# A change to a kernel

A Trainium2 kernel in raw Bass. Each change is traced through the code before it is run; then its result is given, and at the end why.

## The inputs

From the reference program:

~~~python
D_MODEL = 1024
BATCH = 1
SEQ = 256
DEPTH = 1
CHUNK = 64
ATTN_HEADS = 8
ATTN_KV_HEADS = 2
HEAD_DIM = 64
ATTN_WIDTH = ATTN_HEADS * HEAD_DIM
KV_WIDTH = ATTN_KV_HEADS * HEAD_DIM
ATTN_SCALE = HEAD_DIM ** -0.5
IDX_HEADS = 4
IDX_DIM = 64
IDX_ROPE_DIM = 32
IDX_SCALE = (IDX_HEADS ** -0.5) * (IDX_DIM ** -0.5)
IDX_TOPK_MAX = 256
QUERY_BLOCK = 128
POOL_GROUPS = 4
POOL_WINDOWS = (2, 4, 8, 16)
POOL_WIDTH = 512
POOL_GROUP_DIM = POOL_WIDTH // POOL_GROUPS
N_EXPERTS = 32
TOP_K = 4
EXPERT_DIM = D_MODEL
SWIGLU_ALPHA = 1.702
SWIGLU_LIMIT = 7.0
EXPERT_BLOCK = 256
ROPE_THETA = 10000.0
NORM_EPS = 1e-6
IN_SPLITS = (ATTN_WIDTH, KV_WIDTH, KV_WIDTH, IDX_HEADS * IDX_DIM, IDX_DIM, IDX_HEADS, POOL_WIDTH, D_MODEL, D_MODEL)
IN_WIDTH = ATTN_WIDTH + 2 * KV_WIDTH + IDX_HEADS * IDX_DIM + IDX_DIM + IDX_HEADS + POOL_WIDTH + 2 * D_MODEL
kernel_name = "hybrid_dsa_pool_moe_block"
_drawn_inputs = setup_inputs
def setup_inputs(seed: int = 0) -> dict:
    key = jax.random.key(seed)
    ks = jax.random.split(key, 24)
    L = DEPTH
    def normal(k, shape, scale):
        return jax.random.normal(k, shape, jnp.float32) * scale
    x = normal(ks[0], (BATCH, SEQ, D_MODEL), 1.0)
    offsets = jax.random.randint(ks[1], (BATCH, 1), 0, 16, dtype=jnp.int32) * CHUNK
    positions = jnp.arange(SEQ, dtype=jnp.int32)[None, :] + offsets
    return {
        "x": x,
        "positions": positions,
        "norm1_g": 1.0 + normal(ks[2], (L, D_MODEL), 0.05),
        "w_in": normal(ks[3], (L, D_MODEL, IN_WIDTH), D_MODEL ** -0.5),
        "q_norm_g": 1.0 + normal(ks[4], (L, HEAD_DIM), 0.05),
        "k_norm_g": 1.0 + normal(ks[5], (L, HEAD_DIM), 0.05),
        "idx_k_norm_g": 1.0 + normal(ks[6], (L, IDX_DIM), 0.05),
        "idx_k_norm_b": normal(ks[7], (L, IDX_DIM), 0.05),
        "w_branch_attn": normal(ks[8], (L, ATTN_WIDTH, D_MODEL), ATTN_WIDTH ** -0.5),
        "pool_mix_w": normal(ks[9], (L, POOL_GROUPS, POOL_GROUP_DIM, POOL_GROUP_DIM), POOL_GROUP_DIM ** -0.5),
        "pool_scale": 1.0 + normal(ks[10], (L, POOL_WIDTH), 0.05),
        "w_branch_pool": normal(ks[11], (L, POOL_WIDTH, D_MODEL), POOL_WIDTH ** -0.5),
        "w_out": normal(ks[12], (L, D_MODEL, D_MODEL), D_MODEL ** -0.5),
        "norm2_g": 1.0 + normal(ks[13], (L, D_MODEL), 0.05),
        "router_w": normal(ks[14], (L, D_MODEL, N_EXPERTS), D_MODEL ** -0.5),
        "router_b": normal(ks[15], (L, N_EXPERTS), 0.01),
        "w_gate_up": normal(ks[16], (L, N_EXPERTS, D_MODEL, 2 * EXPERT_DIM), D_MODEL ** -0.5),
        "b_gate_up": normal(ks[17], (L, N_EXPERTS, 2 * EXPERT_DIM), 0.02),
        "w_down": normal(ks[18], (L, N_EXPERTS, EXPERT_DIM, D_MODEL), EXPERT_DIM ** -0.5),
        "b_down": normal(ks[19], (L, N_EXPERTS, D_MODEL), 0.02),
    }
def setup_inputs(seed=0):
    import zlib
    import numpy as np
    out = dict(_drawn_inputs(seed))
    spreads = {}
    factors = {'q_norm_g': 2.762, 'b_gate_up': 5.549, 'b_down': 6.459}
    for name, (base, spread) in spreads.items():
        noise = np.random.default_rng([zlib.crc32(name.encode()), seed]).standard_normal(out[name].shape)
        drawn = base * np.exp(spread * noise) if base else spread * noise
        out[name] = __import__('jax').numpy.asarray(drawn.astype(out[name].dtype))
    for name, factor in factors.items():
        out[name] = (out[name] * factor).astype(out[name].dtype)
    return out
~~~

## The kernel

This version passes the check below. Parts that the changes do not touch are left out, as marked.

~~~python
import concourse.bass as bass
from concourse import mybir
from contextlib import ExitStack
P = 128
SEQ = 256
D = 1024
NB = SEQ // P
KC = D // P
HEADS, KV, HD = 8, 2, 64
IH, ID, IROPE = 4, 64, 32
CHUNK = 64
N_SEL = 64
# ... lines 13 to 17 left out
BANK = 512
# ... lines 19 to 32 left out
HALVES = 12
# ... lines 34 to 36 left out
HW = 2048
# ... lines 38 to 49 left out
def block_kernel(nc, x_d, pos_d, w_in, w_a, w_b, w_out, mix_d, router_d, w_gu, w_dn, b_dn,
# ... lines 51 to 56 left out
    with ctx:
        def sb(name, width, dt=f32, parts=P):
            return ctx.enter_context(nc.sbuf_tensor(name, [parts, width], dt))
        def sem(name):
            return ctx.enter_context(nc.semaphore(name))
        def v3(ap, a):
            return ap.rearrange("p (a n) -> p a n", a=a)
# ... lines 64 to 70 left out
        half = [slot[s // 2][:, HW * (s % 2):HW * (s % 2) + HW] for s in range(HALVES)]
# ... lines 72 to 81 left out
        hT_t, siga_t, sigp_t = (scr[:, HW * j:HW * j + HW] for j in range(3))
# ... lines 83 to 95 left out
        small = sb("small", 256)
# ... lines 97 to 114 left out
        qq, pool = v3(q_t[:, :], NB), v3(pool_t[:, :], NB)
# ... lines 116 to 120 left out
        s1, s2, s3, s4 = (v3(t, 4) for t in (pooledT_t[:, 0:512], pooledT_t[:, 512:1024], attnT_t[:, 0:512], attnT_t[:, 512:1024]))
        a11, a12, a21, a22 = hT[:, 0:4, 0:P], hT[:, 4:8, 0:P], hT[:, 0:4, P:2 * P], hT[:, 4:8, P:2 * P]
        gate_w = [[half[8], half[10], half[9], half[11]], [half[0], half[2], half[1], half[3]]]
        gate_t = [[xn_t[:, :], ptb[:, 0:HW]], [half[4], half[5]]]
        wo = [v3(slot[5][:, :], 4), v3(slot[2][:, :], 4)]
        out_w = [wo[0][:, :, 0:512], wo[0][:, :, 512:1024], wo[1][:, :, 0:512], wo[1][:, :, 512:1024]]
        out_t1, out_s1, out_u = v3(xn_t[:, :], 4), v3(sigp_t[:, 0:512], 4), sigp_t[:, 512:1024]
        stack, lgT = invf, sigp_t[:, 0:P]
# ... lines 129 to 134 stand in the diff
        mixw = v3(mixw_t[:, :], GROUPS)
        relu = v3(rel, 4)
# ... lines 137 to 143 left out
        cos_t, sin_t = small[:, 0:64], small[:, 64:128]
# ... lines 145 to 154 left out
        bank = [ctx.enter_context(nc.psum_tensor(f"bank{j}", [P, BANK], f32)) for j in range(8)]
        PAIR = [(0, 1), (2, 3), (4, 5), (0, 1), (4, 5), (0, 1), (2, 3), (4, 5)]
        GATE_BANKS = [[bank[j] for j in (2, 3, 4, 5)], [bank[j] for j in (0, 1, 2, 3)]]
        TB = [bank[6], bank[7]]
        SUM = [[bank[4], bank[0]], [bank[5], bank[1]]]
        GB, DB, TU, XY, SB = bank[0:2], bank[2], [bank[3], bank[6]], bank[4:6], bank[7]
        unit_in = [sem(f"unit_in{s}") for s in range(HALVES)]
        unit_used = [sem(f"unit_used{s}") for s in range(HALVES)]
# ... lines 163 to 170 stand in the diff
        dn_in = [sem(f"dn_in{j}") for j in range(DN_SLOTS)]
        dn_used = [sem(f"dn_used{j}") for j in range(DN_SLOTS)]
# ... lines 173 to 181 left out
        job_ready, job_read = sem("job_ready"), sem("job_read")
# ... lines 183 to 230 left out
        BJ_WB = 4
        X2 = ((1, 2), (4, 3))
        def short_read(eng, n):
            eng.wait_ge(t_read[0], (n + 1) // 2)
            eng.wait_ge(t_read[1], n // 2)
# ... lines 236 to 249 stand in the diff
                    sp.wait_ge(prod_done, N_PROD * (u // 4 - 1))
                elif u in LAST_OF_BRANCH:
                    sp.wait_ge(job_ready, LAST_OF_BRANCH[u])
                else:
                    sp.wait_ge(unit_used[half_of(u)], 2 if u == 16 else 1)
            def pre_unit(u):
# ... lines 256 to 260 left out
                elif u >= HALVES:
# ... lines 262 to 264 left out
                sp.dma_start(v3(half[s][:, 0:w], k), src).then_inc(unit_in[s], 16)
# ... lines 266 to 274 left out
            for h in range(2):
                sp.dma_start(x[:, 0, 512 * h:512 * h + 512], x_d[0:P, 512 * h:512 * h + 512]).then_inc((x_in[0], x_rest)[h], 16)
                sp.dma_start(first[:, 2 * h:2 * h + 2, :], src[:, 2 * h:2 * h + 2, :]).then_inc((weights_begun, unit_in[0])[h], 16)
# ... lines 278 to 286 left out
            sp.wait_ge(t_ready, TJ_O + 2)
            load_gu(2, 0)
# ... lines 289 to 297 stand in the diff
            sp.dma_start(early[0], gu_src(0, 3)[:, 0:HW]).then_inc(early_in[0], 16)
            for j in range(DN_SLOTS):
# ... lines 300 to 380 left out
        def _(pool_e):
            pool_e.wait_ge(unit_in[0], 16)
# ... lines 383 to 385 left out
            pool_e.wait_ge(unit_in[2], 16)
# ... lines 387 to 400 left out
        def _(act):
            def root(col, n, which):
                act.wait_ge(ms_ready, which)
                nc.scalar.activation(small[:, col:col + n], small[:, col:col + n], ACT.Sqrt).then_inc(root_ready, 1)
# ... lines 405 to 408 left out
            for b in range(NB):
# ... lines 410 to 412 left out
                nc.scalar.activation(xn[:, b, :], x[:, b, :], ACT.Square, accum_out=small[:, 128 + b:129 + b]).then_inc(xn_ready, 1)
            root(128, 2, 1)
            act.wait_ge(trig_arg, 2)
            nc.scalar.activation(sin_t, angs[1], ACT.Sin).then_inc(trig_ready, 1)
            nc.scalar.activation(cos_t, angs[3], ACT.Sin).then_inc(trig_ready, 1)
# ... lines 418 to 424 stand in the diff
            def copy_p1(g, gate):
                act.wait_ge(prod_done, N_PROD * g + 1)
                nc.scalar.activation(gate[:, 0, 0:512], GATE_BANKS[g][0][:, :], ACT.Copy).then_inc(p1_copied, 1)
            def gate_rest(g, gate, b, half, count):
                act.wait_ge(prod_read, N_SUM * g + count)
                t = gate[:, b, 512 * half:512 * half + 512]
                nc.scalar.activation(t, t, ACT.Sigmoid, scale=small[:, 128 + b:129 + b]).then_inc(gate_done, 1)
            def tcopy(j, dst, n=BANK, func=ACT.Copy):
                act.wait_ge(t_ready, j + 1)
                src = TB[j % 2][:, 0:n]
                if len(dst.shape) == 3:
                    src = v3(src, dst.shape[1])
                if len(dst.shape) == 4:
                    src = v4(src, dst.shape[1], dst.shape[2])
# ... lines 439 to 446 stand in the diff
            copy_p1(0, siga)
            tcopy(TJ_QI, qiT.rearrange("p k (b t) -> p b k t", b=NB))
# ... lines 449 to 457 left out
            for b in range(NB):
                act.wait_ge(att_masked, b + 1)
                for h in range(HEADS):
                    nc.scalar.activation(att[b][:, h, :], att[b][:, h, :], ACT.Exp,
                                         bias=small[:, 156 + 8 * b + h:157 + 8 * b + h],
                                         accum_out=small[:, 172 + 8 * b + h:173 + 8 * b + h]).then_inc(att_exp, 1)
# ... lines 464 to 475 left out
            tcopy(TJ_P1 + 2, PT[1][:, 1, 0:4, :])
            gate_rest(1, sigp, 1, 0, 7)
# ... lines 478 to 485 stand in the diff
            copy_att(5, att_u4)
            act.wait_ge(prod_done, OUT_PROD + 1)
            nc.scalar.activation(out_u, bank[0][:, :], ACT.Copy).then_inc(p1_copied, 1)
            tcopy(TJ_M + 2, hT[:, 0:4, P:2 * P])
            for b in range(NB):
                act.wait_ge(x2_ready, 2 * b + 2)
                nc.scalar.activation(xn[:, b, :], x[:, b, :], ACT.Square, accum_out=small[:, 128 + b:129 + b]).then_inc(xn_ready, 1)
# ... lines 493 to 495 left out
                nc.scalar.activation(xn[:, b, :].rearrange("p (h k f) -> p h k f", h=2, k=4),
                                     x[:, b, :].rearrange("p (h f k) -> p h k f", h=2, k=4),
                                     ACT.Copy, scale=small[:, 128 + b:129 + b]).then_inc(xn_ready, 1)
            for b in range(NB):
                act.wait_ge(lg_ready, b + 1)
                nc.scalar.activation(rex[:, b, :], lgp[:, b, 0:E], ACT.Exp,
                                     bias=small[:, 190 + b:191 + b]).then_inc(ex_ready, 1)
            def copy_gu(e, through, acted):
                act.wait_ge(gu_done[e], through)
                act.wait_ge(act_ready, acted)
                nc.scalar.activation(gu_sb[:, 0:512], GB[0][:, :], ACT.Copy).then_inc(gu_copied[0], 1)
            def sigmoid(count):
                act.wait_ge(clipped, count)
                nc.scalar.activation(sg, gu1[:, :, 0, :], ACT.Sigmoid, scale=ALPHA).then_inc(sig_ready, 1)
            def copy_d(e, count):
                act.wait_ge(d_done, count)
                nc.scalar.activation(dsb[:, 512 * e:512 * e + 512], DB[:, :], ACT.Copy).then_inc(d_copied, 1)
            def pair(q, q1, q2, q3, last):
                act.wait_ge(done["S"], q)
                nc.scalar.activation(selgT, SB[:, :], ACT.Copy).then_inc(read["S"], 1)
# ... lines 516 to 530 left out
            nc.scalar.activation(gatesT, SB[:, 0:SEQ], ACT.Copy).then_inc(gatesT_read, 1)
# ... lines 532 to 536 left out
            nc.scalar.activation(dsb[:, 512:1024], SB[:, :], ACT.Copy).then_inc(last_copied, 1)
            for b in range(NB):
                act.wait_ge(sum_done, 2 * b + 1)
                nc.scalar.activation(x[:, b, 0:512], SUM[b][0][:, :], ACT.Copy).then_inc(out_ready[0], 1)
# ... lines 541 to 543 left out
        def _(dve):
# ... lines 545 to 550 left out
            def root_and_reciprocal(col, n, scale, which):
                V.tensor_scalar(small[:, col:col + n], small[:, col:col + n], scale, EPS, ALU.mult, ALU.add).then_inc(ms_ready, 1)
                dve.wait_ge(root_ready, 2 * which - 1)
                V.reciprocal(small[:, col:col + n], small[:, col:col + n]).then_inc(root_ready, 1)
                dve.wait_ge(root_ready, 2 * which)
            def gained(j, c0, b, gain):
                dve.wait_ge(t_ready, j + 1)
                g = cols[:, gain + c0:gain + c0 + 4].unsqueeze(2).to_broadcast([P, 4, P])
                V.tensor_tensor(hT[:, c0:c0 + 4, b * P:b * P + P], v3(TB[j % 2][:, :], 4), g, ALU.mult).then_inc(t_read[j % 2], 1)
# ... lines 560 to 578 left out
            V.tensor_scalar(angs[3], angs[4], -1.0, TWO_PI / 4, ALU.mult, ALU.add).then_inc(trig_arg, 1)
# ... lines 580 to 599 left out
            def scaled(src, nh, col, gain):
                r = small[:, col:col + NB * nh].rearrange("p (b h) -> p b h", b=NB).unsqueeze(3).to_broadcast([P, NB, nh, HD])
                g = gain.unsqueeze(1).unsqueeze(1).to_broadcast([P, NB, nh, HD])
                step(V.tensor_tensor(src, src, r, ALU.mult))
                step(V.tensor_tensor(src, src, g, ALU.mult))
            k4 = kvqi[:, :, 0:128].rearrange("p b (h n) -> p b h n", h=KV)
            qi4 = kvqi[:, :, 256:512].rearrange("p b (h n) -> p b h n", h=IH)
            q4 = qq.rearrange("p b (h n) -> p b h n", h=HEADS)
            ki3 = kiwi[:, :, 0:64]
            wi3 = kiwi[:, :, 64:68]
            dve.wait_ge(job_read, 2)
            head_squares(k4, KV, 132)
            V.tensor_tensor(s1, a21, a22, ALU.add).then_inc(sums_ready, 1)
            V.tensor_tensor(s3, a11, a21, ALU.subtract).then_inc(sums_ready, 1)
            dve.wait_ge(sums_ready, 2)
# ... lines 615 to 620 stand in the diff
                out, a, b = [(t1, w12, w11), (w12, w22, w12), (t2, w22, t1), (w11, w21, t2)][i]
                landed = 16 * g + 16
                base = 8 * (1 - g)
                if i == 0:
# ... lines 625 to 631 stand in the diff
                    dve.wait_ge(unit_in[base + 1], landed)
                    dve.wait_ge(prod_done, N_PROD * g + 1)
                if i > 0:
                    dve.wait_ge(part_ready[g], i)
                V.tensor_tensor(out, a, b, ALU.subtract).then_inc(part_ready[g], 1)
            dve.wait_ge(job_read, 4)
            step(V.tensor_reduce(out=small[:, 192:194], in_=ki3, op=ALU.add, axis=AX))
            step(V.tensor_scalar(small[:, 192:194], small[:, 192:194], -1.0 / ID, None, ALU.mult))
            step(V.tensor_tensor(ki3, ki3, small[:, 192:194].unsqueeze(2).to_broadcast([P, NB, ID]), ALU.add))
# ... lines 641 to 646 stand in the diff
            dve.wait_ge(roped, 1)
            step(V.tensor_tensor(ki3, ki3, small[:, 136:138].unsqueeze(2).to_broadcast([P, NB, ID]), ALU.mult))
            step(V.tensor_tensor(ki3, ki3, rows[:, R_IG:R_IG + ID].unsqueeze(1).to_broadcast([P, NB, ID]), ALU.mult))
            step(V.tensor_tensor(ki3, ki3, rows[:, R_IB:R_IB + ID].unsqueeze(1).to_broadcast([P, NB, ID]), ALU.add))
# ... lines 651 to 655 left out
            rope(qi4, [qi4], IH, 16, 2).then_inc(roped, 1)
            dve.wait_ge(roped, 3)
# ... lines 658 to 663 stand in the diff
            scaled(q4, HEADS, 140, rows[:, R_QG:R_QG + HD])
            rope(q4, [q4], HEADS, 32, 1).then_inc(roped, 1)
# ... lines 666 to 671 left out
            def gate_sum(g, *which):
# ... lines 673 to 675 left out
                for i in which:
                    product, out, a, b = [(2, c21, b1, c11), (3, c22, b2, c21), (4, c21, b3, c21), (5, c11, b0, c11),
                                          (6, c12, b1, c22), (6, c22, b3, c22), (7, c21, b2, c21)][i]
                    dve.wait_ge(prod_done, N_PROD * g + product)
# ... lines 680 to 683 left out
                    V.tensor_tensor(out, a, b, ALU.add).then_inc(prod_read, 1)
# ... lines 685 to 707 left out
            for b in range(NB):
# ... lines 709 to 713 left out
                for j in range(HEADS // per):
                    dve.wait_ge(t_ready, first + j + 1)
                    h0 = 4 * (j // 2) + j % 2 if b == 1 else j
                    V.scalar_tensor_tensor(out=att[b][:, h0:h0 + 2 * per - 1:2, :], in0=v3(TB[(first + j) % 2][:, :], per),
                                           scalar=SCALE, in1=pen[:, b, 0:nk].unsqueeze(1).to_broadcast([P, per, nk]),
                                           op0=ALU.mult, op1=ALU.add).then_inc(t_read[(first + j) % 2], 1)
# ... lines 720 to 724 left out
                V.tensor_scalar(mx, mx, -1.0, None, ALU.mult).then_inc(att_masked, 1)
                if b == 0:
                    gate_sum(0, 3, 4)
            def take_pooled(j):
                dve.wait_ge(t_ready, TJ_POOL + j + 1)
                V.tensor_tensor(pooledT[:, 2 * j:2 * j + 2, :], v3(TB[(TJ_POOL + j) % 2][:, :], 2),
                                cols[:, P_PS + 2 * j:P_PS + 2 * j + 2].unsqueeze(2).to_broadcast([P, 2, SEQ]),
                                ALU.mult).then_inc(t_read[(TJ_POOL + j) % 2], 1)
            for b in range(NB):
# ... lines 734 to 737 left out
                V.tensor_tensor(att[b], att[b], sums.unsqueeze(2).to_broadcast([P, HEADS, nk]), ALU.mult).then_inc(prob_ready, 1)
# ... lines 739 to 743 left out
            def tcopy(j, dst):
                dve.wait_ge(t_ready, j + 1)
                V.tensor_copy(dst, v3(TB[j % 2][:, :], 4)).then_inc(t_read[j % 2], 1)
# ... lines 747 to 750 left out
            tcopy(TJ_P1 + 3, PT[1][:, 1, 4:8, :])
            dve.wait_ge(gate_done, 8)
# ... lines 753 to 759 stand in the diff
                ins = V.tensor_tensor(stack, ident[:, 0:E] if c == 0 else stack, ident[:, E * c + E:E * c + 2 * E], ALU.add)
                if c < 2:
                    step(ins)
            ins.then_inc(stack_ready, 1)
            def out_part(i):
                w11, w12, w21, w22 = out_w
                out, a, b = [(out_t1, w12, w11), (w12, w22, w12), (w11, w22, out_t1), (w21, w21, w11)][i]
                if i == 0:
                    dve.wait_ge(t_ready, TJ_P1 + 4)
                    dve.wait_ge(unit_in[half_of(20)], 32)
                    dve.wait_ge(unit_in[half_of(21)], 32)
                else:
                    dve.wait_ge(out_part_ready, i)
                if i == 1:
                    dve.wait_ge(unit_in[half_of(22)], 32)
                    dve.wait_ge(unit_in[half_of(23)], 32)
                elif i >= 2:
                    dve.wait_ge(prod_done, OUT_PROD + i - 1)
                V.tensor_tensor(out, a, b, ALU.subtract).then_inc(out_part_ready, 1)
            def att_parts(i):
                w11, w12, w21, w22 = att_w
                out, a, b = [(att_t1, w12, w11), (w12, w22, w12), (att_t2, w22, att_t1), (w11, w21, att_t2)][i]
                if i == 0:
# ... lines 783 to 792 stand in the diff
                out, a, b, op = [(n1, t21, t22, ALU.add), (n3, t11, t21, ALU.subtract), (n2, n1, t11, ALU.subtract),
                                 (n4, t12, n2, ALU.subtract)][i]
# ... lines 795 to 802 stand in the diff
                V.tensor_tensor(siga[:, b, cols_of], siga[:, b, cols_of], sigp[:, b, cols_of], ALU.add).then_inc(merged_ready, 1)
            gated(BJ_WB, 0, sigp)
# ... lines 805 to 808 left out
                att_sums(i)
            gated(BJ_WB, 1, sigp)
# ... lines 811 to 827 stand in the diff
            tcopy(TJ_M + 1, hT[:, 4:8, 0:P])
            out_part(2)
            tcopy(TJ_M + 3, hT[:, 4:8, P:2 * P])
            tops = small[:, 204:220]
            iota4 = iota.unsqueeze(1).unsqueeze(1).to_broadcast([P, NB, 2, T])
            def out_sum(i):
                out, a, b, op = [(out_s1, a21, a22, ALU.add), (a21, a11, a21, ALU.subtract), (a11, out_s1, a11, ALU.subtract),
                                 (a12, a12, a11, ALU.subtract)][i]
# ... lines 836 to 842 left out
            def out_add(*which):
# ... lines 844 to 846 left out
                for i in which:
                    product, out, a, b = [(1, x11, out_u, x11), (2, x11, p2, x11), (4, out_u, p6, out_u), (4, u4, p5, out_u),
                                          (4, x12, u4, x12), (4, x22, u4, x22), (4, x21, out_u, x21), (5, x12, p3, x12),
                                          (6, x22, p7, x22), (6, x21, p7, x21), (7, x21, p4, x21)][i]
                    dve.wait_ge(prod_done, OUT_PROD + product)
# ... lines 852 to 855 left out
                    V.tensor_tensor(out, a, b, ALU.add).then_inc(out_added, 1)
# ... lines 857 to 859 left out
            def choose(b):
# ... lines 861 to 866 left out
                V.scalar_tensor_tensor(out=lgp[:, b, 0:E], in0=TB[j % 2][:, P:P + E], scalar=small[:, 128 + b:129 + b],
                                       in1=rows[:, R_RB:R_RB + E], op0=ALU.mult, op1=ALU.add).then_inc(t_read[j % 2], 1)
# ... lines 869 to 873 left out
                V.tensor_scalar(small[:, 190 + b:191 + b], tops[:, 8 * b:8 * b + 1], -1.0, None, ALU.mult).then_inc(lg_ready, 1)
# ... lines 875 to 894 left out
            V.tensor_scalar(first_off, TB[j % 2][:, P:P + E], BIG_RANK, None, ALU.add).then_inc(t_read[j % 2], 1)
# ... lines 896 to 906 left out
            V.tensor_tensor(rank[:, 1, :], TB[j % 2][:, 0:E], notm[:, 1, :], ALU.add).then_inc(t_read[j % 2], 1)
# ... lines 908 to 913 left out
            V.tensor_tensor(first_cnt, TU[0][:, 0:E], first_cnt, ALU.add).then_inc(count_read, 1)
# ... lines 915 to 921 left out
            V.tensor_scalar(n_t[:, 0:1], small[:, 223:224], float(PAIRS), float(PAIRS), ALU.mult, ALU.add).then_inc(n_ready, 1)
            dve.wait_ge(n_ready, 1)
            def make_gates():
# ... lines 925 to 928 left out
                V.tensor_tensor(gat, gex, small[:, 220:222].unsqueeze(2).to_broadcast([P, NB, E]), ALU.mult).then_inc(gates_ready, 1)
                dve.wait_ge(gates_ready, 1)
            def take_xgT(count):
                for h in range(2):
                    dve.wait_ge(done[f"X{h}"], count)
                    g = g2_t[:, 4 * h:4 * h + 4].unsqueeze(2).to_broadcast([P, 4, P])
                    V.tensor_tensor(xgT[:, 4 * h:4 * h + 4, :], v3(XY[h][:, :], 4), g, ALU.mult).then_inc(read[f"X{h}"], 1)
            def scale_gates(p, sels, made, made2, turned):
# ... lines 937 to 939 left out
                for b in range(NB):
                    g = gat[:, b, bass.ds(2 * p, 2)].unsqueeze(2).unsqueeze(2).to_broadcast([P, 2, 2, T])
                    V.tensor_tensor(selg[b], sel[:, b, :, :].unsqueeze(2).to_broadcast([P, 2, 2, T]),
                                    g, ALU.mult).then_inc(selg_ready, 1)
                rk = rank[:, :, bass.ds(2 * p, 2)]
                V.tensor_scalar(rk, rk, float(T), None, ALU.subtract).then_inc(rank_down, 1)
# ... lines 946 to 951 left out
            def swiglu(e, expert, cnt, cnt1):
                for h in range(2):
                    dve.wait_ge(done[f"T{h}"], cnt)
                    bias = bgu[:, bass.ds(expert, 1), 4 * h:4 * h + 4, :].rearrange("p e c g -> p (e c) g")
                    V.tensor_tensor(gu1[:, 4 * h:4 * h + 4, :, :], v4(TU[h][:, :], 4, 2),
                                    bias.unsqueeze(3).to_broadcast([P, 4, 2, T]), ALU.add).then_inc(read[f"T{h}"], 1)
# ... lines 958 to 963 left out
                V.scalar_tensor_tensor(out=up1, in0=up1, scalar=1.0, in1=gu1[:, :, 0, :],
                                       op0=ALU.add, op1=ALU.mult).then_inc(prod_ready, 1)
                dve.wait_ge(prod_ready, cnt)
                dve.wait_ge(sig_ready, cnt)
                V.tensor_tensor(actT[e], up1, sg, ALU.mult).then_inc(act_ready, 1)
                dve.wait_ge(act_ready, cnt1)
            def add_to_x(count):
                for j in range(4):
                    b, h = j // 2, j % 2
                    dve.wait_ge(done[f"Y{j}"], count)
                    V.tensor_tensor(x[:, b, 512 * h:512 * h + 512], XY[h][:, :], x[:, b, 512 * h:512 * h + 512],
                                    ALU.add).then_inc(read[f"Y{j}"], 1)
# ... lines 976 to 1005 left out
            for b in range(NB):
                dve.wait_ge(sum_done, 2 * b + 2)
                V.tensor_tensor(x[:, b, 512:1024], SUM[b][1][:, :], x[:, b, 512:1024], ALU.add).then_inc(out_ready[1], 1)
        @block.tensor
        def _(pe):
            MM = nc.tensor.matmul
# ... lines 1012 to 1024 left out
            def transposes(j, srcs):
                dst = t_job(j)
# ... lines 1027 to 1029 left out
            def unit(u):
                s = half_of(u)
                pe.wait_ge(unit_in[s], 16 * (u // HALVES + 1))
                return half[s]
# ... lines 1034 to 1037 left out
            def free_banks(j):
# ... lines 1039 to 1042 left out
                elif j >= 3:
                    pe.wait_ge(job_read, 2 * (j - 2))
            def projection(j, between=None, under={}):
                free_banks(j)
                n = groups[j][1]
                for half in range(2):
                    u = 2 * j + half
                    if u == 0:
                        pe.wait_ge(weights_begun, 16)
                    else:
                        unit(u)
                    w = v3(half_tile(u)[:, 0:4 * n], 4)
                    for b in range(NB):
                        for k in range(4):
                            kc = 4 * half + k
                            if (u, b, k) == (0, 0, 2):
                                unit(u)
                            for call in under.get(8 * half + 4 * b + k, ()):
                                call()
                            ins = MM(bank[PAIR[j][b]][:, 0:n], hT[:, kc, b * P:b * P + P], w[:, k, :],
                                     start=kc == 0, stop=kc == KC - 1)
                            if between is not None and (half, b, k) == (0, 0, 2):
                                between()
                        if between is not None and (half, b) == (0, 0):
                            short_read(pe, TJ_X + 3)
                        elif between is not None and (half, b) == (0, 1):
                            short_read(pe, TJ_X + 4)
                        if half == 0 and b == 1:
                            free_unit(u, ins)
                        if half == 1:
                            ins.then_inc(job_ready, 1)
            def branch(b, j0, u0, nk, lhs, between=()):
                j = j0 + b
                free_banks(j)
                for k in range(nk):
# ... lines 1078 to 1082 left out
                    for h in range(2):
                        ins = MM(bank[PAIR[j][h]][:, :], lhs[:, k, b * P:b * P + P], w[:, k % 2, 512 * h:512 * h + 512],
                                 start=k == 0, stop=k == nk - 1)
                        if k == nk - 1:
                            ins.then_inc(job_ready, 1)
# ... lines 1088 to 1097 left out
            def turn_biases(ks):
                pe.wait_ge(bgu_in, 16)
                for k in ks:
                    for g in range(4):
                        ins = MM(DB[32 * g:32 * g + 32, k * P:k * P + P], ident[:, k::4],
                                 bgu_t[:, :].rearrange("p (e j c g) -> p e j c g", e=E, j=2, c=4)[:, :, :, g, :],
                                 start=True, stop=True)
                if 3 in ks:
                    ins.then_inc(turned_ready, 1)
# ... lines 1107 to 1114 stand in the diff
            def turn_qi():
                pe.wait_ge(roped, 3)
# ... lines 1117 to 1119 left out
            def index_scores(b):
# ... lines 1121 to 1123 left out
                dst = [t_job(j + par) for par in range(2)]
                for i in range(2):
                    for par in range(2):
                        r = 64 * par
                        ins = MM(dst[par][:, i * nk:i * nk + nk], qiT[r:r + 64, i, b * P:b * P + P], kiT_t[r:r + 64, 0:nk],
# ... lines 1129 to 1134 left out
            def scores(b, pair):
# ... lines 1136 to 1139 left out
                dst = [t_job(j + par) for par in range(2)]
# ... lines 1141 to 1152 left out
            def mix(j):
                pe.wait_ge(late_in, 32)
                pe.wait_ge(job_read, 8)
                dst = t_job(TJ_MIX + j)
# ... lines 1157 to 1163 left out
            def pooled(j):
                short_read(pe, TJ_MIX + 2)
                dst = t_job(TJ_POOL + j)
# ... lines 1167 to 1170 left out
            def attended(b):
                short_read(pe, TJ_P1 + 4)
                dst = t_job(TJ_O + b)
                for kv in range(KV):
                    for par in range(2):
                        for kb in range(b + 1):
                            h0 = 4 * kv + par
                            ins = MM(dst[64 * par:64 * par + 64, kv * 2 * P:(kv + 1) * 2 * P],
# ... lines 1179 to 1181 left out
            def gates(g, under):
                b0, b1, b2, b3 = GATE_BANKS[g]
                w11, w12, w21, w22 = (v3(w, 4) for w in gate_w[g])
                t1, t2 = (v3(t, 4) for t in gate_t[g])
                t3, t4 = w12, w11
                def product(i, acc, lhs, rhs):
                    for k in range(4):
                        for call in under.get(4 * i + k, ()):
                            call()
                        ins = MM(acc[:, :], lhs[:, k, :], rhs[:, k, :], start=k == 0, stop=k == 3)
# ... lines 1192 to 1198 stand in the diff
                pe.wait_ge(sums_ready, 4)
                pe.wait_ge(part_ready[g], 3)
                product(1, b1, s2, t2)
                if g == 0:
                    pe.wait_ge(job_read, 6)
                else:
                    pe.wait_ge(prod_read, 4)
                product(2, b2, s1, t1)
                if g == 1:
                    pe.wait_ge(prod_read, 5)
                product(3, b3, s3, t3)
                unit(9 + 4 * g)
# ... lines 1211 to 1225 left out
            branch(0, BJ_WB, 16, 4, pooledT, ((1, lambda: turn_probs(1, 1, 0)), (2, lambda: turn_probs(1, 1, 1))))
            branch(1, BJ_WB, 16, 4, pooledT, ((0, lambda: attended(0)), (2, lambda: attended(1))))
# ... lines 1228 to 1232 left out
            def attention_branch():
                w11, t3, w21, w22 = att_w
                t11, t12, t21, t22 = att_a
                n1, n2, n3, n4 = att_s
                def product(acc, lhs, rhs, fresh):
# ... lines 1238 to 1261 stand in the diff
                for g in halves:
                    pe.wait_ge(x2_ready, X2[b][g])
# ... lines 1264 to 1277 left out
            def logits(b):
                pe.wait_ge(stack_ready, 1)
                pe.wait_ge(lgT_read, b + 1)
                MM(TB[TJ_R[b] % 2][:, P:P + E], lgT, stack, start=True, stop=True).then_inc(t_ready, 1)
            def ranks(b):
                pe.wait_ge(chosen_ready, b + 1)
                dst = t_job(TJ_RANK[b])
                if b == 0:
                    MM(dst[:, 0:E], tri, msk[:, b, :], start=True, stop=True)
                    MM(dst[:, P:P + E], ones, msk[:, b, :], start=True, stop=True).then_inc(t_ready, 1)
                else:
                    MM(dst[:, 0:E], tri, msk[:, b, :], start=True, stop=True).then_inc(t_ready, 1)
                    MM(TU[0][:, 0:E], ones, msk[:, b, :], start=True, stop=True).then_inc(count_ready, 1)
# ... lines 1291 to 1304 left out
            def out_projection(under):
                w11, t3, w21, w22 = out_w
                t2, t4 = w11, w21
                s3, s2, s4 = a21, a11, a12
                def product(i, acc, lhs, rhs):
                    for k in range(4):
                        for call in under.get(4 * i + k, ()):
                            call()
                        ins = MM(acc[:, :], lhs[:, k, :], rhs[:, k, :], start=k == 0, stop=k == 3)
                    ins.then_inc(prod_done, 1)
                pe.wait_ge(job_read, 2 * (BJ_WB + NB))
# ... lines 1316 to 1404 left out
            def gate_up(e, landed, copied, taken, between, first=False, whole=False):
                for h in range(2):
                    pe.wait_ge(gu_copied[h], copied)
# ... lines 1408 to 1434 left out
            def turn(copied, freed):
                for h in range(2):
                    pe.wait_ge(gu_copied[h], copied)
# ... lines 1438 to 1442 left out
            def down(e, j, landed, acted, copied):
                if j == 0:
                    pe.wait_ge(act_ready, acted)
                    pe.wait_ge(d_copied, copied)
# ... lines 1447 to 1458 left out
            def add_to_sums(e, b, turned, copied):
                if e == 0:
                    pe.wait_ge(read["S"], turned)
                    pe.wait_ge(d_copied, copied)
# ... lines 1463 to 1578 left out
~~~

## The check

Each version is built for the chip and then run in the instruction-level simulator with its race detector on. The run must end, and the outputs must be finite and agree with the reference within bounds. A version can fail by a data race, a semaphore race, a deadlock, NaN or inf, wrong values, a read of memory that it has not written, or a refusal by the build. The simulator fills memory that was never written with NaN and refuses most reads of bytes that still belong to an earlier tile.

## Change 1, to the kernel above

~~~diff
--- before.py
+++ after.py
@@ -129,6 +129,9 @@
         att_w = [v3(half[u], 2)[:, :, 512 * h:512 * h + 512] for u in (8, 9) for h in range(2)]
         att_t1, att_t2 = v3(slot[8][:, 0:1024], 2), v3(slot[8][:, 3072:4096], 2)
         att_s = [v3(kqT_t[:, 256 * i:256 * i + 256], 2) for i in range(4)]
+        query_w = [v3(half[u], 4)[:, :, 256 * h:256 * h + 256] for u in (4, 5) for h in range(2)]
+        query_t1, query_t2 = v3(siga_t[:, 0:1024], 4), v3(siga_t[:, 1024:2048], 4)
+        query_out = [qq[:, b, 256 * h:256 * h + 256] for b in range(NB) for h in range(2)]
         att_p1, att_u2, att_u4 = hT_t[:, 0:512], hT_t[:, 1024:1536], hT_t[:, 1536:2048]
         att_a = [attnT[:, 2 * k:2 * k + 2, b * P:b * P + P] for b in range(NB) for k in range(2)]
         bands = v4(bands_t, GROUPS, 3)
@@ -163,8 +166,9 @@
         sums_ready, part_ready = sem("sums_ready"), [sem("part_ready0"), sem("part_ready1")]
         prod_done, prod_read = sem("prod_done"), sem("prod_read")
         out_sums_ready, out_part_ready, out_added = sem("out_sums_ready"), sem("out_part_ready"), sem("out_added")
+        query_added = sem("query_added")
         p1_copied, gate_done = sem("p1_copied"), sem("gate_done")
-        att_part, att_sum, att_prod, att_copied = sem("att_part"), sem("att_sum"), sem("att_prod"), sem("att_copied")
+        block_part, block_sum, block_prod, block_copied = sem("block_part"), sem("block_sum"), sem("block_prod"), sem("block_copied")
         gu_in = [sem(f"gu_in{s}") for s in range(GU_SLOTS)]
         big_in = [sem(f"big_in{t}") for t in range(4)]
         gu_used = [sem(f"gu_used{s}") for s in range(GU_SLOTS)]
@@ -236,14 +240,15 @@
         def half_of(u):
             return u if u < HALVES else (0, 1, 2, 3, 6, 7, 8, 9, 10, 11, 4, 5)[u - HALVES]
         N_PROD, N_SUM, OUT_PROD = 7, 7, 14
-        LAST_OF_BRANCH = {17: 2 * (BJ_WB + NB)}
-        ATT_PROD = 7
+        LAST_OF_BRANCH = {17: 2 * (BJ_WB + NB - 1)}
+        BLOCK_PROD, BLOCK_PART, BLOCK_COPY = 7, 4, 3
+        ATT_M, ATT_P, ATT_S, ATT_C = 7, 4, 0, 3
         block = ctx.enter_context(nc.Block())
         @block.sync
         def _(sp):
             def unit_free(u):
                 if u < 8 and u % 2 == 1:
-                    sp.wait_ge(job_ready, u + 1)
+                    sp.wait_ge(job_ready, u + 1 if u < 4 else u - 1)
                 elif u < 8:
                     sp.wait_ge(unit_used[u], 1)
                 elif u < 16:
@@ -289,9 +294,9 @@
             load_gu(3, 2)
             units_used(16)
             load_gu(4, 1)
-            sp.wait_ge(job_ready, 2 * (BJ_WB + NB))
+            sp.wait_ge(job_ready, 2 * (BJ_WB + NB - 1))
             load_gu(7, 1)
-            sp.wait_ge(att_prod, ATT_PROD)
+            sp.wait_ge(block_prod, ATT_M + BLOCK_PROD)
             load_gu(5, 1)
             load_gu(6, 1)
             sp.wait_ge(t_ready, TJ_M + 4)
@@ -418,7 +423,7 @@
             act.wait_ge(root_ready, 2)
             def job(j, dst):
                 for b in range(NB):
-                    act.wait_ge(job_ready, 2 * j + b + 1)
+                    act.wait_ge(job_ready, 2 * (j if j < 2 else j - 1) + b + 1)
                     n = groups[j][1]
                     src = bank[PAIR[j][b]][:, 0:n]
                     nc.scalar.activation(dst[:, b, :], src, ACT.Copy, scale=small[:, 128 + b:129 + b]).then_inc(job_read, 1)
@@ -439,8 +444,14 @@
                 nc.scalar.activation(dst, src, func).then_inc(t_read[j % 2], 1)
             job(0, kvx[:, :, 0:290])
             job(1, kvx[:, :, 290:580])
+            def query(product, i, b, signal, n):
+                act.wait_ge(block_prod, product)
+                nc.scalar.activation(query_out[i], bank[4][:, 0:256], ACT.Copy, scale=small[:, 128 + b:129 + b]).then_inc(signal, n)
+            query(1, 0, 0, block_copied, 1)
             root(132, 6, 2)
-            job(2, qq)
+            query(3, 2, 1, block_copied, 1)
+            query(5, 3, 1, block_copied, 1)
+            query(7, 1, 0, job_read, 2)
             root(140, 16, 3)
             job(3, pool)
             tcopy(TJ_K, kT.rearrange("p k (b t) -> p b k t", b=NB))
@@ -478,8 +489,8 @@
             for b in range(NB):
                 tcopy(TJ_O + b, attnT[:, :, b * P:b * P + P])
             def copy_att(product, dst):
-                act.wait_ge(att_prod, product)
-                nc.scalar.activation(dst, bank[2][:, :], ACT.Copy).then_inc(att_copied, 1)
+                act.wait_ge(block_prod, ATT_M + product)
+                nc.scalar.activation(dst, bank[2][:, :], ACT.Copy).then_inc(block_copied, 1)
             copy_att(1, att_p1)
             copy_att(3, att_u2)
             tcopy(TJ_M, hT[:, 0:4, 0:P])
@@ -615,6 +626,27 @@
             V.tensor_tensor(s2, s1, a11, ALU.subtract).then_inc(sums_ready, 1)
             dve.wait_ge(sums_ready, 3)
             V.tensor_tensor(s4, a12, s2, ALU.subtract).then_inc(sums_ready, 1)
+            def query_part(i):
+                w11, w12, w21, w22 = query_w
+                out, a, b = [(query_t1, w12, w11), (w12, w22, w12), (query_t2, w22, query_t1), (w11, w21, query_t2)][i]
+                if i == 0:
+                    dve.wait_ge(unit_in[4], 16)
+                else:
+                    dve.wait_ge(block_part, i)
+                if i == 1:
+                    dve.wait_ge(unit_in[5], 16)
+                elif i == 3:
+                    dve.wait_ge(block_prod, 1)
+                V.tensor_tensor(out, a, b, ALU.subtract).then_inc(block_part, 1)
+            def query_add(i, b, acc, product, copied, before):
+                dve.wait_ge(block_prod, product)
+                dve.wait_ge(block_copied, copied)
+                if before:
+                    dve.wait_ge(query_added, before)
+                V.scalar_tensor_tensor(out=query_out[i], in0=acc[:, 0:256], scalar=small[:, 128 + b:129 + b], in1=query_out[i],
+                                       op0=ALU.mult, op1=ALU.add).then_inc(query_added, 1)
+            for i in range(3):
+                query_part(i)
             def part(g, i):
                 w11, w12, w21, w22 = gate_w[g]
                 t1, t2 = gate_t[g]
@@ -625,7 +657,7 @@
                     dve.wait_ge(unit_in[base], landed)
                     dve.wait_ge(unit_in[base + 2], landed)
                     if g == 1:
-                        dve.wait_ge(job_ready, 6)
+                        dve.wait_ge(block_prod, BLOCK_PROD)
                 elif i == 1:
                     dve.wait_ge(unit_in[base + 3], landed)
                 elif i == 3:
@@ -641,6 +673,7 @@
             step(V.tensor_tensor(v3(rtmp[3][:, 0:NB * ID], NB), ki3, ki3, ALU.mult))
             step(V.tensor_reduce(out=small[:, 136:138], in_=v3(rtmp[3][:, 0:NB * ID], NB), op=ALU.add, axis=AX))
             root_and_reciprocal(132, 6, 1.0 / HD, 2)
+            query_part(3)
             scaled(k4, KV, 132, rows[:, R_KG:R_KG + HD])
             dve.wait_ge(trig_ready, 2)
             rope(k4, [kdup[:, :, :, 0:64], kdup[:, :, :, 64:128]], KV, 32, 1).then_inc(roped, 1)
@@ -658,6 +691,11 @@
             step(V.tensor_scalar(wi3, wi3, IDX_SCALE, None, ALU.mult))
             part(0, 0)
             part(0, 1)
+            query_add(0, 0, bank[5], 2, 1, 0)
+            query_add(3, 1, bank[3], 5, 3, 0)
+            query_add(2, 1, bank[3], 5, 2, 0)
+            query_add(2, 1, bank[2], 6, 2, 3)
+            dve.wait_ge(query_added, 4)
             dve.wait_ge(job_read, 6)
             head_squares(q4, HEADS, 140)
             root_and_reciprocal(140, 16, 1.0 / HD, 3)
@@ -753,7 +791,7 @@
             def gated(j0, b, gate):
                 j = j0 + b
                 for h in range(2):
-                    dve.wait_ge(job_ready, 2 * j + 1 + h)
+                    dve.wait_ge(job_ready, 2 * (j - 1) + 1 + h)
                     V.tensor_tensor(gate[:, b, 512 * h:512 * h + 512], bank[PAIR[j][h]][:, :],
                                     gate[:, b, 512 * h:512 * h + 512], ALU.mult).then_inc(job_read, 1)
             for c in range(3):
@@ -783,10 +821,10 @@
                     dve.wait_ge(unit_in[half_of(18)], 32)
                     dve.wait_ge(unit_in[half_of(19)], 32)
                 else:
-                    dve.wait_ge(att_part, i)
+                    dve.wait_ge(block_part, ATT_P + i)
                 if i == 3:
-                    dve.wait_ge(att_prod, 1)
-                V.tensor_tensor(out, a, b, ALU.subtract).then_inc(att_part, 1)
+                    dve.wait_ge(block_prod, ATT_M + 1)
+                V.tensor_tensor(out, a, b, ALU.subtract).then_inc(block_part, 1)
             def att_sums(i):
                 t11, t12, t21, t22 = att_a
                 n1, n2, n3, n4 = att_s
@@ -795,8 +833,8 @@
                 if i == 0:
                     short_read(dve, TJ_O + 2)
                 else:
-                    dve.wait_ge(att_sum, i)
-                V.tensor_tensor(out, a, b, op).then_inc(att_sum, 1)
+                    dve.wait_ge(block_sum, ATT_S + i)
+                V.tensor_tensor(out, a, b, op).then_inc(block_sum, 1)
             def merge(b, h, branch_out):
                 cols_of = slice(512 * h, 512 * h + 512)
                 step(V.tensor_tensor(siga[:, b, cols_of], branch_out, siga[:, b, cols_of], ALU.mult))
@@ -811,17 +849,17 @@
             dve.wait_ge(job_read, 2 * (BJ_WB + NB))
             att_parts(3)
             out_part(1)
-            dve.wait_ge(att_copied, 1)
-            dve.wait_ge(att_prod, 2)
+            dve.wait_ge(block_copied, ATT_C + 1)
+            dve.wait_ge(block_prod, ATT_M + 2)
             step(V.tensor_tensor(att_p1, bank[3][:, :], att_p1, ALU.add))
             merge(0, 0, att_p1)
-            dve.wait_ge(att_copied, 2)
-            dve.wait_ge(att_prod, 4)
+            dve.wait_ge(block_copied, ATT_C + 2)
+            dve.wait_ge(block_prod, ATT_M + 4)
             step(V.tensor_tensor(att_u2, bank[4][:, :], att_u2, ALU.add))
-            dve.wait_ge(att_copied, 3)
+            dve.wait_ge(block_copied, ATT_C + 3)
             step(V.tensor_tensor(att_u4, bank[4][:, :], att_u4, ALU.add))
             merge(1, 1, att_u4)
-            dve.wait_ge(att_prod, 7)
+            dve.wait_ge(block_prod, ATT_M + 7)
             merge(0, 1, bank[2][:, :])
             step(V.tensor_tensor(att_u2, bank[5][:, :], att_u2, ALU.add))
             merge(1, 0, att_u2)
@@ -1107,8 +1145,33 @@
             turn_x(0)
             short_read(pe, TJ_X + 1)
             projection(0, lambda: turn_x(1))
-            for j in range(1, 4):
-                projection(j)
+            projection(1)
+            def query_projection():
+                w11, t3, w21, w22 = query_w
+                t4 = w11
+                def product(acc, lhs, rhs, fresh):
+                    for k in range(4):
+                        ins = MM(acc[:, 0:256], lhs[:, k, :], rhs[:, k, :], start=fresh and k == 0, stop=k == 3,
+                                 skip_group_check=not fresh)
+                    ins.then_inc(block_prod, 1)
+                unit(4)
+                product(bank[4], a11, w11, True)
+                unit(5)
+                product(bank[5], a12, w21, True)
+                pe.wait_ge(block_copied, 1)
+                pe.wait_ge(sums_ready, 4)
+                pe.wait_ge(block_part, 3)
+                product(bank[4], s2, query_t2, False)
+                pe.wait_ge(job_read, 4)
+                product(bank[3], s3, t3, True)
+                pe.wait_ge(block_copied, 2)
+                product(bank[4], s1, query_t1, False)
+                pe.wait_ge(block_part, 4)
+                product(bank[2], a22, t4, True)
+                pe.wait_ge(block_copied, 3)
+                product(bank[4], s4, w22, False)
+            query_projection()
+            projection(3)
             def turn_k():
                 pe.wait_ge(roped, 1)
                 transposes(TJ_K, [kdup[:, b, kv, :] for b in range(NB) for kv in range(KV)])
@@ -1192,7 +1255,7 @@
                     ins.then_inc(prod_done, 1)
                 unit(8 + 4 * g)
                 if g == 0:
-                    pe.wait_ge(job_read, 4)
+                    pe.wait_ge(query_added, 4)
                 else:
                     pe.wait_ge(job_read, 8)
                 product(0, b0, a11, w11)
@@ -1238,24 +1301,24 @@
                     for k in range(2):
                         ins = MM(acc[:, :], lhs[:, k, :], rhs[:, k, :], start=fresh and k == 0, stop=k == 1,
                                  skip_group_check=not fresh)
-                    ins.then_inc(att_prod, 1)
+                    ins.then_inc(block_prod, 1)
                 pe.wait_ge(prod_read, 2 * N_SUM)
                 unit(18)
                 product(bank[2], t11, w11, True)
                 unit(19)
                 product(bank[3], t12, w21, True)
-                pe.wait_ge(att_copied, 1)
-                pe.wait_ge(att_part, 3)
-                pe.wait_ge(att_sum, 4)
+                pe.wait_ge(block_copied, ATT_C + 1)
+                pe.wait_ge(block_part, ATT_P + 3)
+                pe.wait_ge(block_sum, ATT_S + 4)
                 product(bank[2], n2, att_t2, False)
                 pe.wait_ge(job_read, 2 * (BJ_WB + 1))
                 product(bank[4], n3, t3, True)
-                pe.wait_ge(att_copied, 2)
+                pe.wait_ge(block_copied, ATT_C + 2)
                 product(bank[2], n1, att_t1, False)
                 turn_merged(0, 0)
-                pe.wait_ge(att_part, 4)
+                pe.wait_ge(block_part, ATT_P + 4)
                 product(bank[5], t22, w11, True)
-                pe.wait_ge(att_copied, 3)
+                pe.wait_ge(block_copied, ATT_C + 3)
                 product(bank[2], n4, w22, False)
             attention_branch()
             def turn_x2(b, halves):
~~~

### Trace

1. The hunks, in diff order:
   - Views: `query_w` (four [P,4,256] quarters of halves 4 and 5), `query_t1`/`query_t2` in `siga_t`, `query_out` in `qq`.
   - Semaphores: `query_added` is new; the `att_*` four become `block_*`.
   - Constants: `LAST_OF_BRANCH` becomes 10; offsets `ATT_M, ATT_P, ATT_S, ATT_C = 7, 4, 0, 3`.
   - SP: the odd-unit thresholds, the branch wait, and `block_prod` 14.
   - ACT: `job` renumbers its waits; `job(2, qq)` becomes four `query` copies from bank 4, the last adding 2 to `job_read`.
   - DVE: `query_part`, four `query_add`, a new guard in `part(1, 0)`, shifted counts in `gated` and the attention code.
   - PE: `projection(2)` becomes seven products in banks 4, 5, 3, 2; `gates(0)` waits on `query_added` 4; the attention counts move.

2. Is the algebra right? `a11`/`a12` are token block 0 with K chunks 0–3 and 4–7; `a21`/`a22` are token block 1. Half 4 holds K chunks 0–3 and half 5 holds 4–7, so w11, w12, w21, w22 are correct quarters. The sums are s1=a21+a22, s2=s1-a11, s3=a11-a21, s4=a12-s2. The parts are t1=w12-w11, w12:=w22-w12 (t3), t2=w22-t1, w11:=w21-t2 (negated t4).
   - Bank 4 holds P1=a11·w11 and is copied to output 0.
   - It gains s2·t2 (U2), copied to output 2, then s1·t1 (U4), copied to output 3, then s4·w22, copied to output 1.
   - The adds put P2 from bank 5 on output 0, P7 from bank 3 on outputs 3 and 2, and a22·t4 from bank 2 on output 2.
   Thus C11=P1+P2, C12=U4+P3, C21=U2+P7-P4, C22=U4+P7. The row scales are block 0 for outputs 0 and 1, block 1 for 2 and 3, matching the calls. The values are right.

3. Does bank 4 accumulate across copies? Product 1 has start at k=0; products 3, 5 and 7 have start false on the same 256 columns. The Trainium skill's PSUM page says a matmul without the first flag adds where the written bit is set, and permits a synchronised read inside a group. Banks 5, 3 and 2 are different banks, so their starts do not clear it.

4. Are weight overwrites ordered? `query_part(0)` waits `unit_in[4]` 16 and reads w12, w11. Part 1 waits `block_part` 1 and `unit_in[5]`, then replaces w12; PE reads only w11 and w21 then. Part 2 waits 2, so t1 is complete. Part 3 waits `block_part` 3 and `block_prod` 1, so P1 has consumed old w11. PE waits `block_part` 3 before t2, t3 and t1, and 4 before t4. w21 and w22 are never rewritten.

5. Can bank reads and writes meet? Bank 3 was job 1's second bank; `pe.wait_ge(job_read, 4)` follows both of its copies. Bank 2 is covered by the same wait. Bank 4 is untouched since the kernel began, and no printed line writes bank 5 before product 2. Product 3 follows `block_copied` 1, product 5 follows 2, product 7 follows 3. DVE reads bank 5 after product 2, bank 3 after product 5 (later than its product 4), and bank 2 after product 6. ACT meanwhile reads bank 4 only. `projection(3)` uses banks 0 and 1.

6. Does `gates(0)` take the banks safely? Its banks are 2, 3, 4, 5. `query_added` 4 means DVE has finished with 5, 3 and 2. Bank 4 is first written by `product(2, b2...)` behind `job_read` 6, and only `query(7, 1, 0, job_read, 2)` brings the count from 4 to 6. This closes the less obvious bank.

7. Are the outputs ordered? Output 0 is copied at `block_copied` 1, output 2 at 2, output 3 at 3, matching the `copied` arguments. The second add to output 2 waits `query_added` 3. `head_squares(q4...)` follows `query_added` 4 and `job_read` 6, the latter covering output 1.

8. Is there a cycle? ACT after job 1 needs only product 1, and PE reaches it without DVE's parts. ACT then waits `ms_ready` 2. DVE has issued parts 0–2, which need loads 4 and 5, and reaches the statistic. Part 3 needs product 1 only. ACT's copies at 3 and 5 free products 5 and 7. DVE's `part(0,0)` and `part(0,1)` need units 8, 10 and 11, not gate products. The adds then finish and `root(140...)` gets its operand after `query(7...)`. No cycle appears in the printed lines.

9. Do the counts close?
   - `job_ready`: jobs 0, 1, 3 reach 2, 4, 6; the branches reach 8 and 10. `job(3)` waits 5, 6. `gated` waits 7, 8, then 9, 10.
   - `job_read`: 2+2+2+2 by ACT plus 4 by `gated` gives 12, matching `2 * (BJ_WB + NB)`.
   - `block_part` is 4, `block_prod` 7 and `block_copied` 3 before attention, equal to its offsets. `block_sum` starts at 0.
   - Each `block_*` semaphore is raised by one engine.

10. Does SP free halves early? Unit 7 waits `job_ready` 6, the end of job 3. Unit 5 would wait only 4, before the query products, and unit 4 would wait `unit_used[4]`, whose increment went with `projection(2)`. Is either reached? Half 4 and 5 next hold `gate_t[1]`, written by DVE after `block_prod` 7, with units 22 and 23 after that. The waits before those loads are in the left-out lines 256–264; no printed line calls `unit_free(4)` or `unit_free(5)`. This remains a risk, not a finding.

11. Is `siga_t` free for t1 and t2? `copy_p1(0, siga)` waits `prod_done` 1, raised after all seven query products on PE, and the skill states matmuls complete in order. DVE's gate sums come later still. The locations of `rtmp` and the angle temporaries are left out. ACT also writes `qq` earlier than before, ahead of `root(132...)`, and aliases of `q_t` are likewise unseen.

12. Are the operands legal? `scalar_tensor_tensor` has one PSUM tensor, one SBUF tensor and a [P,1] scalar. Outputs are 256 columns, within a bank. The skill overview describes compute semaphores as stepping by 1, while `then_inc(job_read, 2)` adds 2; nothing printed shows a refusal. No printed wait needs the value 5.

13. Weighed together, the visible algebra, counts and banks close. The riskiest new access is the reuse of bank 4 by `gates(0)`, closed by `pe.wait_ge(job_read, 6)`. Residual risk lies in hidden aliases, the unit-4/5 release and the step of 2. The forecast is that the version passes.

Verdict before the run: it passes the check (chance of passing: 80 in 100).

### Result

The version passed the check. It also gave the right result on a Trainium2 chip.

## Why change 1 passed

A near version deadlocked:

~~~text
DeadlockException: Deadlock detected!
simulate(): machine quiescent with 15 timeline(s) still parked — deadlock:
  The program has branches, so an instruction said to be still to come may never run.
  Core 0: SP is stuck at I-107 (DMACopy, kernel.py:272): job_ready (Sem182) is 10 and must be >= 12. Everything found on this core that adds to it has run; PE I-1974 (Matmult, kernel.py:1122) is the last in program order.
  Core 0: DVE is stuck at I-1121 (TensorTensor, kernel.py:795): job_ready (Sem182) is 10 and must be >= 11. Every
~~~

From that version to this one:

~~~diff
--- before.py
+++ after.py
@@ -241,5 +241,5 @@
             return u if u < HALVES else (0, 1, 2, 3, 6, 7, 8, 9, 10, 11, 4, 5)[u - HALVES]
         N_PROD, N_SUM, OUT_PROD = 7, 7, 14
-        LAST_OF_BRANCH = {17: 2 * (BJ_WB + NB)}
+        LAST_OF_BRANCH = {17: 2 * (BJ_WB + NB - 1)}
         BLOCK_PROD, BLOCK_PART, BLOCK_COPY = 7, 4, 3
         ATT_M, ATT_P, ATT_S, ATT_C = 7, 4, 0, 3
@@ -295,5 +295,5 @@
             units_used(16)
             load_gu(4, 1)
-            sp.wait_ge(job_ready, 2 * (BJ_WB + NB))
+            sp.wait_ge(job_ready, 2 * (BJ_WB + NB - 1))
             load_gu(7, 1)
             sp.wait_ge(block_prod, ATT_M + BLOCK_PROD)
@@ -792,5 +792,5 @@
                 j = j0 + b
                 for h in range(2):
-                    dve.wait_ge(job_ready, 2 * j + 1 + h)
+                    dve.wait_ge(job_ready, 2 * (j - 1) + 1 + h)
                     V.tensor_tensor(gate[:, b, 512 * h:512 * h + 512], bank[PAIR[j][h]][:, :],
                                     gate[:, b, 512 * h:512 * h + 512], ALU.mult).then_inc(job_read, 1)
~~~

The easiest place to break was the count on `job_ready`. Before the change, jobs 0 to 3 gave 8 increments and the two `branch` calls gave 4, so 12 was reachable. `projection(2)` gave 2 of them; the query products raise `block_prod` instead. Now jobs 0, 1 and 3 give 6 and the branches bring the total to 10.

Both versions already renumber ACT's wait in `job` and the odd-unit thresholds in `unit_free`. Three more lines keep the remaining consumers in step: `LAST_OF_BRANCH = {17: 2 * (BJ_WB + NB - 1)}` asks for 10, SP's wait before `load_gu(7, 1)` asks for 10, and `2 * (j - 1) + 1 + h` asks for 7, 8, 9, 10.

The near version kept the old forms of these three. Its `gated` waits were 9, 10, 11, 12, and both SP waits were 12. The message agrees: `job_ready` is 10, DVE (I-1121) needs 11, SP (I-107) needs 12, and everything found that adds to it has run. DVE's 11 is `gated(BJ_WB, 1, sigp)` at h = 0. The message does not say which of the two SP waits I-107 carries.

The rule comes from the code and the message: a wait above the sum of all increments never opens. In the bank reuse, `pe.wait_ge(query_added, 4)` and `pe.wait_ge(job_read, 6)` guard banks 2 to 5.

The trace in hindsight. The forecast was right. Step 9 decided it: it recounted `job_ready` as 2, 4, 6, 8, 10 against waits of 7, 8, 9, 10, exactly where the near version stopped. Step 10 rested on the left-out callers of `unit_free`, and step 11 on the left-out places of `rtmp`, the angle temporaries and any alias of `q_t`. The pass shows that none of these doubts, nor the `then_inc(job_read, 2)` of step 12, failed the check; the separate chip run gave the right result too.

To carry over. When a change replaces a job that raised a shared counting semaphore, recompute the largest total it can still reach and every later wait on it, on each engine and in lookup tables such as `LAST_OF_BRANCH`.
